# A change to a kernel

A Trainium2 kernel in Tile. Each change is traced through the code before it is run; then its result is given, and at the end why.

## The reference

~~~python
import jax, jax.numpy as jnp
from jax import lax
import numpy as np
D_MODEL = 1024
BATCH = 1
SEQ = 1024
DEPTH = 1
CHUNK = 64
Q_BLOCK = 128
A_HEADS = 8
A_HEAD_DIM = D_MODEL // 16
A_WIDTH = A_HEADS * A_HEAD_DIM
POOL_WINDOWS = (2, 4, 8, 16)
POOL_GROUPS = len(POOL_WINDOWS)
POOL_WIDTH = D_MODEL // 4
POOL_GROUP_DIM = POOL_WIDTH // POOL_GROUPS
CONV_WIDTH = D_MODEL // 4
CONV_K = 3
N_BRANCH = 3
MIX_WIDTH = A_WIDTH + POOL_WIDTH + CONV_WIDTH
D_FF = 4 * D_MODEL
RMS_EPS = 1e-6
NEG_INF = -1e30
IN_COLS = 3 * A_WIDTH + A_HEADS + POOL_WIDTH + 3 * CONV_WIDTH + N_BRANCH * D_MODEL
kernel_name = 'hybrid_fox_pool_conv_block'
def rmsnorm(x, g):
    xf = x.astype(jnp.float32)
    y = xf * lax.rsqrt(jnp.mean(xf * xf, axis=-1, keepdims=True) + RMS_EPS)
    return (y * g.astype(jnp.float32)).astype(x.dtype)
def forgetting_attention(q, k, v, f_logit):
    b, s, h, dh = q.shape
    q = q.transpose(0, 2, 1, 3)
    k = k.transpose(0, 2, 1, 3)
    v = v.transpose(0, 2, 1, 3)
    log_f = jax.nn.log_sigmoid(f_logit.astype(jnp.float32))
    cum_f = jnp.cumsum(log_f, axis=1).transpose(0, 2, 1)
    scale = dh ** -0.5
    outs = []
    for i in range(s // Q_BLOCK):
        qs, qe = i * Q_BLOCK, (i + 1) * Q_BLOCK
        qb = q[:, :, qs:qe]
        kb = k[:, :, :qe]
        vb = v[:, :, :qe]
        logits = jnp.einsum('bhqd,bhkd->bhqk', qb, kb).astype(jnp.float32) * scale
        logits = logits + cum_f[:, :, qs:qe, None] - cum_f[:, :, None, :qe]
        causal = jnp.arange(qs, qe)[:, None] >= jnp.arange(qe)[None, :]
        logits = jnp.where(causal[None, None], logits, NEG_INF)
        p = jax.nn.softmax(logits, axis=-1).astype(v.dtype)
        outs.append(jnp.einsum('bhqk,bhkd->bhqd', p, vb))
    o = jnp.concatenate(outs, axis=2)
    return o.transpose(0, 2, 1, 3).reshape(b, s, h * dh)
def pool_mixer(u, w_pool, pool_scale):
    b, s, _ = u.shape
    uf = u.astype(jnp.float32)
    cs = jnp.cumsum(uf, axis=1)
    groups = []
    for g, w in enumerate(POOL_WINDOWS):
        sl = slice(g * POOL_GROUP_DIM, (g + 1) * POOL_GROUP_DIM)
        cs_g = cs[..., sl]
        lagged = jnp.pad(cs_g, ((0, 0), (w, 0), (0, 0)))[:, :s]
        count = jnp.minimum(jnp.arange(1, s + 1, dtype=jnp.float32), float(w))
        groups.append((cs_g - lagged) / count[None, :, None] - uf[..., sl])
    p = jnp.stack(groups, axis=2).astype(u.dtype)
    y = jnp.einsum('bsgc,gcd->bsgd', p, w_pool).reshape(b, s, POOL_WIDTH)
    return y * pool_scale
def short_conv(h, b_gate, c_gate, conv_w):
    u = c_gate * h
    y = lax.conv_general_dilated(
        u, conv_w[:, None, :].astype(u.dtype), window_strides=(1,), padding=[(CONV_K - 1, 0)],
        dimension_numbers=('NWC', 'WIO', 'NWC'), feature_group_count=CONV_WIDTH)
    return b_gate * y
def hybrid_layer(x, c, w_ada, b_ada, g_mix_pre, g_mix_post, g_ff_pre, g_ff_post, w_in, b_f,
                 w_pool, pool_scale, conv_w, w_branch, w_out, w_ff1, w_ff2):
    b, s, d = x.shape
    mod = jax.nn.silu(c) @ w_ada + b_ada
    shift_m, scale_m, gate_m, shift_f, scale_f, gate_f = jnp.split(mod, 6, axis=-1)
    h = rmsnorm(x, g_mix_pre) * (1.0 + scale_m[:, None]) + shift_m[:, None]
    z = h @ w_in
    sizes = [A_WIDTH, A_WIDTH, A_WIDTH, A_HEADS, POOL_WIDTH, CONV_WIDTH, CONV_WIDTH, CONV_WIDTH]
    cuts = [int(v) for v in np.cumsum(sizes)]
    q, k, v, fl, pu, ch, cb, cc, gl = jnp.split(z, cuts, axis=-1)
    heads = (b, s, A_HEADS, A_HEAD_DIM)
    br_a = forgetting_attention(q.reshape(heads), k.reshape(heads), v.reshape(heads), fl + b_f)
    br_b = pool_mixer(pu, w_pool, pool_scale)
    br_c = short_conv(ch, cb, cc, conv_w)
    gates = jax.nn.sigmoid(gl).reshape(b, s, N_BRANCH, d)
    wa = w_branch[:A_WIDTH]
    wb = w_branch[A_WIDTH:A_WIDTH + POOL_WIDTH]
    wc = w_branch[A_WIDTH + POOL_WIDTH:]
    merged = gates[:, :, 0] * (br_a @ wa) + gates[:, :, 1] * (br_b @ wb) + gates[:, :, 2] * (br_c @ wc)
    y = merged @ w_out
    x = x + gate_m[:, None] * rmsnorm(y, g_mix_post)
    h2 = rmsnorm(x, g_ff_pre) * (1.0 + scale_f[:, None]) + shift_f[:, None]
    y2 = jnp.square(jax.nn.relu(h2 @ w_ff1)) @ w_ff2
    return x + gate_f[:, None] * rmsnorm(y2, g_ff_post)
def setup_inputs(seed: int = 0) -> dict:
    key = jax.random.key(seed)
    ks = jax.random.split(key, 20)
    def nrm(k, shape, std):
        return jax.random.normal(k, shape, jnp.float32) * std
    d = D_MODEL
    branch_row_scale = jnp.concatenate([
        jnp.full((A_WIDTH,), A_WIDTH ** -0.5, jnp.float32),
        jnp.full((POOL_WIDTH,), POOL_WIDTH ** -0.5, jnp.float32),
        jnp.full((CONV_WIDTH,), CONV_WIDTH ** -0.5, jnp.float32)])
    return {
        'x': nrm(ks[0], (BATCH, SEQ, d), 1.0),
        'c': nrm(ks[1], (BATCH, d), 1.0),
        'w_ada': nrm(ks[2], (DEPTH, d, 6 * d), 0.5 * d ** -0.5),
        'b_ada': nrm(ks[3], (DEPTH, 6 * d), 0.02),
        'g_mix_pre': 1.0 + nrm(ks[4], (DEPTH, d), 0.05),
        'g_mix_post': 1.0 + nrm(ks[5], (DEPTH, d), 0.05),
        'g_ff_pre': 1.0 + nrm(ks[6], (DEPTH, d), 0.05),
        'g_ff_post': 1.0 + nrm(ks[7], (DEPTH, d), 0.05),
        'w_in': nrm(ks[8], (DEPTH, d, IN_COLS), d ** -0.5),
        'b_f': 3.0 + nrm(ks[9], (DEPTH, A_HEADS), 0.1),
        'w_pool': nrm(ks[10], (DEPTH, POOL_GROUPS, POOL_GROUP_DIM, POOL_GROUP_DIM), POOL_GROUP_DIM ** -0.5),
        'pool_scale': 1.0 + nrm(ks[11], (DEPTH, POOL_WIDTH), 0.1),
        'conv_w': nrm(ks[12], (DEPTH, CONV_K, CONV_WIDTH), CONV_K ** -0.5),
        'w_branch': nrm(ks[13], (DEPTH, MIX_WIDTH, d), 1.0) * branch_row_scale[None, :, None],
        'w_out': nrm(ks[14], (DEPTH, d, d), d ** -0.5),
        'w_ff1': nrm(ks[15], (DEPTH, d, D_FF), d ** -0.5),
        'w_ff2': nrm(ks[16], (DEPTH, D_FF, d), D_FF ** -0.5),
    }
def reference(x, c, w_ada, b_ada, g_mix_pre, g_mix_post, g_ff_pre, g_ff_post, w_in, b_f,
              w_pool, pool_scale, conv_w, w_branch, w_out, w_ff1, w_ff2):
    for l in range(DEPTH):
        x = hybrid_layer(x, c, w_ada[l], b_ada[l], g_mix_pre[l], g_mix_post[l], g_ff_pre[l], g_ff_post[l],
                         w_in[l], b_f[l], w_pool[l], pool_scale[l], conv_w[l], w_branch[l], w_out[l],
                         w_ff1[l], w_ff2[l])
    return x
_drawn_inputs = setup_inputs
def setup_inputs(seed=0):
    import zlib
    import numpy as np
    out = dict(_drawn_inputs(seed))
    spreads = {}
    factors = {'g_mix_post': 3.491,
     'g_ff_pre': 3.494,
     'g_ff_post': 4.117,
     'b_f': 64.0,
     'pool_scale': 3.445}
    for name, (base, spread) in spreads.items():
        noise = np.random.default_rng([zlib.crc32(name.encode()), seed]).standard_normal(out[name].shape)
        drawn = base * np.exp(spread * noise) if base else spread * noise
        out[name] = __import__('jax').numpy.asarray(drawn.astype(out[name].dtype))
    for name, factor in factors.items():
        out[name] = (out[name] * factor).astype(out[name].dtype)
    return out
~~~

## The kernel

This version passes the check below.

~~~python
from contextlib import ExitStack
import concourse.bass as bass
import concourse.tile as tile
from concourse import mybir
from concourse.masks import make_identity
from concourse._compat import with_exitstack
F32 = mybir.dt.float32
F32R = mybir.dt.float32r
BF16 = mybir.dt.bfloat16
AF = mybir.ActivationFunctionType
ALU = mybir.AluOpType
P = 128
S = 1024
D = 1024
KT = D // P
NT = S // P
NH = 8
DH = 64
HALF = 512
DFF = 4096
NF = DFF // P
EPS = 1e-6
NEG = -1e30
VA = 4 * DH + NH
VB = 4 * DH
CHS = (2,) * 14 + (4,)
XE = "GGAAGAVA"
PLAN = {
    0: "h1", 5: "q1 k1", 14: "p0 q2 b1 m0", 22: "p1 q3 m1",
}
ORDER = (0, 2, 3, 1)
DEPTH = 2
ATT = "GGGM"
POOL_SPLIT_END = 20
C_BADA, C_GMPRE, C_GMPOST, C_GFPRE, C_GFPOST, C_PS, C_CW = 0, 48, 56, 64, 72, 80, 82
N_COLS = 88
@with_exitstack
def kernel_body(
    ctx: ExitStack,
    tc: tile.TileContext,
    x: bass.AP,
    c: bass.AP,
    w_ada: bass.AP,
    cols: bass.AP,
    b_f: bass.AP,
    w_in: bass.AP,
    w_va: bass.AP,
    w_vb: bass.AP,
    w_pool: bass.AP,
    w_branch: bass.AP,
    w_out: bass.AP,
    w_ff1: bass.AP,
    w_ff2: bass.AP,
    out: bass.AP,
):
    nc = tc.nc
    V, A, G, T = nc.vector, nc.scalar, nc.gpsimd, nc.tensor
    const = ctx.enter_context(tc.tile_pool(name="const", bufs=1))
    small = ctx.enter_context(tc.tile_pool(name="small", bufs=4))
    big = ctx.enter_context(tc.tile_pool(name="big", bufs=1))
    psum = ctx.enter_context(tc.tile_pool(name="psum", bufs=1, space=bass.MemoryType.PSUM))
    dram = ctx.enter_context(tc.tile_pool(name="dram", bufs=1, space=bass.MemoryType.DRAM))
    BUFS = {"H": 16, "B": 16, "M": 8, "raw": 2, "whi": 2, "wlo": 2, "G": 4}
    PBUFS = {"mm": 3, "s": 2, "pt": 1, "pu": 1, "av": 1}
    two = [False, 0]
    uid = [0]
    def sb(tag, dtype=F32, shape=(P, 1024), name=None):
        uid[0] += 1
        return big.tile(list(shape), dtype, tag=tag, name=f"{name or tag}_{uid[0]}", bufs=BUFS[tag])
    def ps(tag, shape=(P, HALF)):
        if tag == "pt" and two[0]:
            two[1] ^= 1
            tag = ("pt", "pu")[two[1]]
        uid[0] += 1
        return psum.tile(list(shape), F32, tag=tag, name=f"ps_{tag}_{uid[0]}", bufs=PBUFS[tag])
    def f32(ap):
        return ap.bitcast(F32)
    def split(hi, lo, src):
        A.activation(hi, src, AF.Copy)
        V.tensor_tensor(out=lo, in0=src, in1=f32(hi), op=ALU.subtract)
    def pool_split(hi, lo, src):
        G.tensor_scalar(hi, src, 1.0, 0.0, op0=ALU.mult, op1=ALU.add)
        G.tensor_tensor(out=lo, in0=src, in1=f32(hi), op=ALU.subtract)
    def mixed_split(hi, lo, src):
        G.tensor_scalar(hi, src, 1.0, 0.0, op0=ALU.mult, op1=ALU.add)
        with tc.high_priority():
            V.tensor_tensor(out=lo, in0=src, in1=f32(hi), op=ALU.subtract)
    def early_split(hi, lo, src):
        with tc.high_priority():
            A.activation(hi, src, AF.Copy)
        G.tensor_tensor(out=lo, in0=src, in1=f32(hi), op=ALU.subtract)
    def load_w(src, parts=split, tag=None, rtag=None):
        raw = sb(rtag or tag or "raw", name="wr")
        nc.sync.dma_start(raw, src)
        hi = sb(tag or "whi", F32R, name="whi")
        lo = sb(tag or "wlo", F32R, name="wlo")
        parts(hi, lo, raw)
        return hi, lo
    ccol = const.tile([P, KT], F32, name="ccol")
    nc.sync.dma_start(ccol, c)
    x_t = [None] * NT
    def load_x(t):
        x_t[t] = sb("B", name="x")
        nc.sync.dma_start(x_t[t], x[t])
    for t in range(4):
        load_x(t)
    colt = const.tile([P, N_COLS], F32, name="colt")
    nc.sync.dma_start(colt, cols)
    bfb = const.tile([P, NH], F32, name="bfb")
    nc.sync.dma_start(bfb, b_f.broadcast_to([P, NH]))
    zero = const.tile([P, 1], F32, name="zero")
    V.memset(zero, 0.0)
    epst = const.tile([P, 1], F32, name="epst")
    V.memset(epst, 0.25 * EPS)
    misc = sb("B", name="misc")
    ones = misc[:, 0:P]
    V.memset(ones, 1.0)
    ident = const.tile([P, P], F32, name="ident")
    make_identity(nc, ident)
    tri = misc[:, P:2 * P]
    G.memset(tri, 1.0)
    G.affine_select(out=tri, in_=tri, compare_op=ALU.is_ge, fill=0.0, base=0,
                    pattern=[[1, P]], channel_multiplier=-1)
    identb = const.tile([P, P], BF16, name="identb")
    G.tensor_copy(identb, ident)
    maskb = const.tile([P, P], BF16, name="maskb")
    G.memset(maskb, 0.0)
    G.affine_select(out=maskb, in_=maskb, compare_op=ALU.is_ge, fill=NEG, base=0,
                    pattern=[[-1, P]], channel_multiplier=1)
    modc = const.tile([P, 48], F32, name="modc")
    am = const.tile([P, 8], F32, name="am")
    af = const.tile([P, 8], F32, name="af")
    inv = const.tile([P, 2, 16], F32, name="inv")
    for i in range(16):
        G.memset(inv[:, :, i:i + 1], float(i + 1))
    for g in range(4):
        r0 = (g % 2) * 64
        sl = inv[r0:r0 + 64, g // 2, :]
        G.tensor_scalar(sl, sl, float(2 << g), None, op0=ALU.min)
    V.reciprocal(inv, inv)
    sc = const.tile([P, KT], F32, name="sc")
    ec = const.tile([P, KT], F32, name="ec")
    A.activation(ec, ccol, AF.Exp, scale=-1.0)
    sq_i = A.activation(am, ec, AF.Sqrt)
    V.tensor_scalar(sc, ec, 1.0, None, op0=ALU.add)
    V.reciprocal(sc, sc)
    V.tensor_tensor(out=sc, in0=sc, in1=ccol, op=ALU.mult)
    cb = sb("G", name="cb")
    for n in range(2):
        pcb = ps("pt")
        for i in range(4):
            k = 4 * n + i
            T.matmul(pcb[:, i * P:(i + 1) * P], sc[:, k:k + 1].broadcast_to([P, P]), ident, start=True, stop=True)
        cb_i = V.tensor_copy(cb[:, n * HALF:(n + 1) * HALF], pcb)
    wpb = const.tile([P, 2, P], F32, name="wpb")
    G.memset(wpb, 0.0)
    br_d = dram.tile([KT, P, S], F32, name="br_d")
    x2_d = dram.tile([NT, P, D], F32, name="x2_d")
    nck_d = dram.tile([NH, S], F32, name="nck_d")
    gr_d = dram.tile([2, D], F32, name="gr_d")
    cb_d = dram.tile([1, D], F32, name="cb_d")
    cbs = [cb]
    def ada(i, tag):
        w = sb(tag, name="wa")
        nc.sync.dma_start(w, w_ada[i])
        V.tensor_tensor_reduce(out=w, in0=w, in1=cbs[0], scale=1.0, scalar=colt[:, C_BADA + i:C_BADA + i + 1],
                               op0=ALU.mult, op1=ALU.add, accum_out=modc[:, i:i + 1])
    def rstd(ssq, r):
        n = ssq.shape[-1]
        u, w, q = (small.tile([P, n], F32, tag=f"r{i}", name="ru") for i in range(3))
        A.activation(u, ssq, AF.Sqrt, bias=epst, scale=0.25 / D)
        V.tensor_scalar(w, ssq, 0.25 / D, 0.25 * EPS, op0=ALU.mult, op1=ALU.add)
        V.reciprocal(q, u)
        for i in range(n):
            cs = slice(i, i + 1)
            V.scalar_tensor_tensor(out=w[:, cs], in0=w[:, cs], scalar=q[:, cs], in1=u[:, cs],
                                   op0=ALU.mult, op1=ALU.add)
        return V.reciprocal(r, w)
    ssq = const.tile([P, NT], F32, name="ssq")
    rs0 = const.tile([P, NT], F32, name="rs0")
    hT = [[sb("H", F32R, name=f"hT{k}{i}") for i in range(2)] for k in range(KT)]
    wvA = [None] * 4
    wvB = [None] * 4
    fl = const.tile([P, NT, NH], F32, name="fl")
    vS = [None] * NT
    def norm_half(hf):
        sq = sb("B" if hf else "raw", name="sq")
        for t in range(4 * hf, 4 * hf + 4):
            with tc.issue_after(sq_i.ins):
                A.activation(sq, x_t[t], AF.Square, accum_out=ssq[:, t:t + 1])
        after, last_a = cb_i, None
        for t0 in range(4 * hf, 4 * hf + 4, 2):
            with tc.issue_after(after.ins):
                r_i = rstd(ssq[:, t0:t0 + 2], rs0[:, t0:t0 + 2])
            if hf == 0:
                after = r_i
            for t in (t0, t0 + 1):
                r, xt = rs0[:, t:t + 1], x_t[t]
                if XE[t] == "V":
                    i = V.tensor_scalar(xt, xt, r, None, op0=ALU.mult)
                    after = i if hf == 0 else after
                elif XE[t] == "A":
                    last_a = A.activation(xt, xt, AF.Copy, scale=r)
                else:
                    G.tensor_scalar(xt, xt, r, 0.0, op0=ALU.mult, op1=ALU.add)
        return after, last_a
    def hT_half(hf, k):
        p = ps("pt")
        for i in range(4):
            T.transpose(p[:, i * P:(i + 1) * P], x_t[4 * hf + i][:, k * P:(k + 1) * P], ident)
        h = sb("G", name="h32", shape=(P, HALF))
        A.activation(h, p, AF.Identity, bias=modc[:, k:k + 1], scale=am[:, k:k + 1])
        cs = slice(hf * HALF, (hf + 1) * HALF)
        A.activation(hT[k][0][:, cs], h, AF.Copy)
        V.tensor_tensor(out=hT[k][1][:, cs], in0=h, in1=f32(hT[k][0][:, cs]), op=ALU.subtract)
    def v_chain(t, part, tag):
        n = VA if part == 0 else VB
        p = ps(tag)
        tk = slice(t * P, (t + 1) * P)
        for k in range(KT):
            w = (wvA, wvB)[part][k // 2]
            wh, wl = w[:, k % 2, 0, :], w[:, k % 2, 1, :]
            hh, hl = hT[k][0][:, tk], hT[k][1][:, tk]
            T.matmul(p[:, :n], hh, wh, start=(k == 0), stop=False)
            T.matmul(p[:, :n], hh, wl, start=False, stop=False)
            T.matmul(p[:, :n], hl, wh, start=False, stop=(k == KT - 1))
        if part == 0:
            vS[t] = sb("B", F32R, (P, NH, 2, DH), name="vS")
            V.tensor_tensor(out=fl[:, t, :], in0=p[:, VB:VA], in1=bfb, op=ALU.add)
        hs = slice(4 * part, 4 * part + 4)
        pv = p[:, 0:VB].rearrange("p (h d) -> p h d", h=4)
        A.activation(vS[t][:, hs, 0, :], pv, AF.Copy)
        V.tensor_tensor(out=vS[t][:, hs, 1, :], in0=pv, in1=f32(vS[t][:, hs, 0, :]), op=ALU.subtract)
    xv_i, xa_i = norm_half(0)
    uw = [None] * 3
    U_LOADS = {0: (0, 11, pool_split, None), 2: (1, 10, early_split, None), 4: (2, 12, early_split, "B")}
    for k in range(KT):
        with tc.issue_after(xv_i.ins):
            ada(8 + k, "B")
            ada(k, "B")
        V.scalar_tensor_tensor(out=am[:, k:k + 1], in0=modc[:, 8 + k:9 + k], scalar=1.0,
                               in1=colt[:, C_GMPRE + k:C_GMPRE + k + 1], op0=ALU.add, op1=ALU.mult)
        if k % 2 == 0:
            wvA[k // 2] = sb("M", F32R, (P, 2, 2, VA), name="wva")
        raw = sb("raw", name="wvr", shape=(P, VA))
        nc.sync.dma_start(raw, w_va[k])
        pool_split(wvA[k // 2][:, k % 2, 0, :], wvA[k // 2][:, k % 2, 1, :], raw)
        hT_half(0, k)
        if k in U_LOADS:
            with tc.issue_after(xa_i.ins):
                i, m, parts, tag = U_LOADS[k]
                uw[i] = load_w(w_in[m], parts, tag, "B")
    def load_wvb(k2):
        raw = sb("raw", name="wvr", shape=(P, 2, VB))
        nc.sync.dma_start(raw, w_vb[k2])
        wvB[k2] = sb("M", F32R, (P, 2, 2, VB), name="wvb")
        (split if k2 % 2 else pool_split)(wvB[k2][:, :, 0, :], wvB[k2][:, :, 1, :], raw)
    for i in (0, 2):
        load_x(4 + i)
        load_x(5 + i)
        load_wvb(i)
        load_wvb(i + 1)
    nc.sync.dma_start(cb_d, cb[0:1, :])
    for g in range(4):
        r0 = (g % 2) * 64
        nc.sync.dma_start(wpb[r0:r0 + 64, g // 2, r0:r0 + 64], w_pool[g])
    def gemm_T(wts, rhs, ks, hf, tag):
        p = ps(tag)
        cs = slice(hf * HALF, (hf + 1) * HALF)
        wh, wl = wts
        n = len(ks)
        for i, (kw, kr) in enumerate(ks):
            a, b = wh[:, kw * P:(kw + 1) * P], wl[:, kw * P:(kw + 1) * P]
            r0, r1 = rhs[kr][0][:, cs], rhs[kr][1][:, cs]
            T.matmul(p, a, r0, start=(i == 0), stop=False)
            T.matmul(p, a, r1, start=False, stop=False)
            T.matmul(p, b, r0, start=False, stop=(i == n - 1))
        return p
    K8 = [(k, k) for k in range(KT)]
    def conv_taps(m, u, y, hf):
        cw = [colt[:, C_CW + 3 * m + j:C_CW + 3 * m + j + 1] for j in range(3)]
        a, b = hf * HALF, (hf + 1) * HALF
        V.tensor_scalar(y[:, a:b], u[:, a:b], cw[2], None, op0=ALU.mult)
        for d in (1, 2):
            lo = max(a, d)
            V.scalar_tensor_tensor(out=y[:, lo:b], in0=u[:, lo - d:b - d], scalar=cw[2 - d], in1=y[:, lo:b],
                                   op0=ALU.mult, op1=ALU.add)
    def conv0_half(hf):
        cs = slice(hf * HALF, (hf + 1) * HALF)
        A.activation(cu0[:, cs], gemm_T(uw[1], hT, K8, hf, "s"), AF.Copy)
        V.tensor_tensor(out=cu0[:, cs], in0=gemm_T(uw[0], hT, K8, hf, "av"), in1=cu0[:, cs], op=ALU.mult)
        pb = gemm_T(uw[2], hT, K8, hf, "pu")
        conv_taps(0, cu0, cy0, hf)
        V.tensor_tensor(out=cy0[:, cs], in0=pb, in1=cy0[:, cs], op=ALU.mult)
    for t, tag in zip(range(4), ("mm", "mm", "mm", "s")):
        v_chain(t, 0, tag)
    cu0 = sb("G", name="cu")
    cy0 = sb("B", name="cy")
    conv0_half(0)
    norm_half(1)
    for t, tag in zip(range(4), ("mm", "mm", "mm", "s")):
        if t == 3:
            two[0] = True
            hT_half(1, 0)
            hT_half(1, 1)
        v_chain(t, 1, tag)
    for k in range(2, KT):
        hT_half(1, k)
    for t, tag in zip(range(4, 8), ("mm", "mm", "mm", "s")):
        v_chain(t, 0, tag)
    conv0_half(1)
    nc.sync.dma_start(br_d[6], cy0)
    for t, tag in zip(range(4, 8), ("mm", "mm", "mm", "s")):
        v_chain(t, 1, tag)
    NFL = NT * NH
    flat = fl.rearrange("p t h -> p (t h)")
    e1, s1, s2, q1, lff, pre_f = (misc[:, 256 + i * NFL:256 + (i + 1) * NFL] for i in range(6))
    ncr = misc[:, 640:640 + P]
    V.tensor_scalar(s1, flat, -1.0, None, op0=ALU.mult)
    V.tensor_tensor(out=s1, in0=s1, in1=flat, op=ALU.min)
    A.activation(e1, s1, AF.Exp)
    V.tensor_scalar(s1, e1, 2.0, None, op0=ALU.add)
    V.reciprocal(s1, s1)
    V.tensor_tensor(out=s1, in0=s1, in1=e1, op=ALU.mult)
    V.tensor_tensor(out=s2, in0=s1, in1=s1, op=ALU.mult)
    V.tensor_scalar(q1, s2, 2.0 / 17, 2.0 / 15, op0=ALU.mult, op1=ALU.add)
    for d in (13, 11, 9, 7, 5, 3, 1):
        V.tensor_tensor(out=q1, in0=q1, in1=s2, op=ALU.mult)
        V.tensor_scalar(q1, q1, 2.0 / d, None, op0=ALU.add)
    V.tensor_tensor(out=q1, in0=q1, in1=s1, op=ALU.mult)
    lf = lff.rearrange("p (t h) -> p t h", h=NH)
    V.tensor_scalar(lff, flat, 0.0, None, op0=ALU.min)
    V.tensor_tensor(out=lff, in0=lff, in1=q1, op=ALU.subtract)
    pre = pre_f.rearrange("p (t h) -> p t h", h=NH)
    V.memset(pre[:, 0, :], 0.0)
    for t in range(1, NT):
        V.tensor_tensor(out=pre[:, t, :], in0=pre[:, t - 1, :], in1=lf[:, t - 1, :], op=ALU.add)
    pc = ps("av")
    T.matmul(pc[:, :NFL], tri, lff, start=True, stop=False)
    T.matmul(pc[:, :NFL], ones, pre_f, start=False, stop=True)
    cum = const.tile([P, NT, NH], F32, name="cum")
    V.tensor_copy(cum.rearrange("p t h -> p (t h)"), pc[:, :NFL])
    pr = ps("pt")
    T.transpose(pr[:NFL, :P], cum.rearrange("p t h -> p (t h)"), ident)
    V.tensor_scalar(ncr[:NFL], pr[:NFL, :P], -1.0, None, op0=ALU.mult)
    nc.sync.dma_start(nck_d.rearrange("h (t k) -> t h k", k=P), ncr[:NFL, :])
    def proj(m, evac):
        wts = load_w(w_in[m], mixed_split if m < POOL_SPLIT_END else split)
        for hf in range(2):
            evac(gemm_T(wts, hT, K8, hf, "mm"), hf, slice(hf * HALF, (hf + 1) * HALF))
    A0, B0 = slice(0, 64), slice(64, 128)
    def qk_pair(p):
        QS = [sb("M", F32R, name="qs") for _ in range(2)]
        KH = [sb("M", F32R, name="kh") for _ in range(2)]
        KL = sb("M", F32R, name="kl")
        def ev_q(pp, hf, cs):
            for h, (own, oth) in enumerate(((A0, B0), (B0, A0))):
                A.activation(QS[h][own, cs], pp[own], AF.Copy, scale=0.125)
                V.scalar_tensor_tensor(out=QS[h][oth, cs], in0=pp[own], scalar=0.125,
                                       in1=f32(QS[h][own, cs]), op0=ALU.mult, op1=ALU.subtract)
        def ev_k(pp, hf, cs):
            for h, (own, oth) in enumerate(((A0, B0), (B0, A0))):
                A.activation(KH[h][own, cs], pp[own], AF.Copy)
                G.tensor_scalar(KH[h][oth, cs], f32(KH[h][own, cs]), 1.0, 0.0, op0=ALU.mult, op1=ALU.add)
                V.tensor_tensor(out=KL[own, cs], in0=pp[own], in1=f32(KH[h][own, cs]), op=ALU.subtract)
        proj(2 * p, ev_q)
        proj(2 * p + 1, ev_k)
        return QS, KH, KL
    br_sb = {}
    last_pe = [None]
    def att_scores(hd, cq, QS, KH, KL, nck):
        h = hd % 2
        own = (A0, B0)[h]
        Pt = []
        for i in (2 * cq, 2 * cq + 1):
            L = (i + 1) * P
            if cq < 2:
                if i % 2 == 0:
                    pk = sb("B", name="prob", shape=(P, 2, HALF))
                pr_ = pk[:, i % 2, :]
            else:
                pr_ = sb("B", name="prob")
            mn = small.tile([P, 1], F32, tag="mn", name="mn")
            qs = slice(i * P, (i + 1) * P)
            npc = (L + HALF - 1) // HALF
            for pc_ in range(npc):
                c0 = pc_ * HALF
                n = min(HALF, L - c0)
                nn = max(n, 256)
                s = ps("s")
                last = pc_ == npc - 1
                T.matmul(s[:, :nn], QS[h][:, qs], KH[h][:, c0:c0 + nn], start=True, stop=False)
                T.matmul(s[:, :nn], QS[h][own, qs], KL[own, c0:c0 + nn], start=False, stop=not last)
                if last:
                    T.matmul(s[:, n - P:n], identb, maskb, start=False, stop=True)
                V.tensor_tensor_reduce(out=pr_[:, c0:c0 + n], in0=s[:, :n], in1=nck[:, c0:c0 + n],
                                       scale=-1.0, scalar=(3e38 if pc_ == 0 else mn),
                                       op0=ALU.add, op1=ALU.min, accum_out=mn)
            cq_ = cum[:, i, hd:hd + 1]
            V.scalar_tensor_tensor(out=mn, in0=mn, scalar=cq_, in1=cq_, op0=ALU.subtract, op1=ALU.add)
            sm = small.tile([P, 1], F32, tag="sm", name="sm")
            A.activation(pr_[:, :L], pr_[:, :L], AF.Exp, bias=mn, scale=-1.0, accum_out=sm)
            V.reciprocal(sm, sm)
            G.tensor_scalar(pr_[:, :L], pr_[:, :L], sm, 0.0, op0=ALU.mult, op1=ALU.add)
            Pt.append(pr_)
        return Pt
    def att_values(hd, cq, Pt, att):
        own = (A0, B0)[hd % 2]
        av = ps("av")
        nj = 2 * cq + 2
        for j0 in range(0, nj, 2):
            diag = j0 == nj - 2
            pt = ps("pt")
            PT = sb("B", F32R, (P, 2, HALF), name="PT")
            o0 = P if diag else 0
            if diag:
                G.tensor_scalar(PT[:, :, 0:P], zero.unsqueeze(2).broadcast_to([P, 2, P]), 1.0, 0.0, op0=ALU.mult, op1=ALU.add)
            offs = [256 * (1 - jj if diag else jj) for jj in range(2)]
            for jj in range(2):
                for qq in range(2):
                    o = offs[jj] + qq * P
                    if o >= o0:
                        T.transpose(pt[:, o:o + P], Pt[qq][:, (j0 + jj) * P:(j0 + jj + 1) * P], ident)
            split(PT[:, 0, o0:], PT[:, 1, o0:], pt[:, o0:])
            for jj in range(2):
                j = j0 + jj
                st = vS[j][:, hd, :, :].rearrange("p a d -> p (a d)")
                for pp in range(2):
                    last_pe[0] = T.matmul(av[:, :256], st, PT[:, pp, offs[jj]:offs[jj] + 256],
                             start=(j == 0 and pp == 0), stop=(j == nj - 1 and pp == 1))
        tmp = small.tile([64, 256], F32, tag="t256", name="avt", bufs=2)
        A.activation(tmp, av[B0, :256], AF.Copy)
        V.tensor_tensor(out=att[own, cq * 256:(cq + 1) * 256], in0=av[A0, :256], in1=tmp, op=ALU.add)
    def load_nck(hd):
        nck = sb("B", name="nck")
        nc.sync.dma_start(nck, nck_d[hd:hd + 1, :].broadcast_to([P, S]))
        return nck
    def pool_unit(m):
        u, sA, sB = sb("G", name="pu"), sb("G", name="psa"), sb("B", name="psb")
        proj(8 + m, lambda pp, hf, cs: A.activation(u[:, cs], pp, AF.Copy))
        src, cur = u, sA
        sums = {}
        for g in range(2 * m + 2):
            w = 1 << g
            V.tensor_copy(cur[:, 0:w], src[:, 0:w])
            V.tensor_tensor(out=cur[:, w:], in0=src[:, w:], in1=src[:, :S - w], op=ALU.add)
            sums[g] = cur
            src, cur = cur, (sB if cur is sA else sA)
        pm = sums[2 * m]
        for r in range(2):
            g = 2 * m + r
            rows = slice(r * 64, r * 64 + 64)
            sm_, o_ = sums[g][rows], pm[rows]
            V.tensor_tensor(out=o_[:, 0:16], in0=sm_[:, 0:16], in1=inv[rows, m, :], op=ALU.mult)
            V.tensor_tensor(out=o_[:, 0:16], in0=o_[:, 0:16], in1=u[rows, 0:16], op=ALU.subtract)
            V.scalar_tensor_tensor(out=o_[:, 16:], in0=sm_[:, 16:], scalar=1.0 / (2 << g),
                                   in1=u[rows, 16:], op0=ALU.mult, op1=ALU.subtract)
        return m, pm, sums[2 * m + 1]
    def pool_map(m, pm, o):
        for hf in range(2):
            cs = slice(hf * HALF, (hf + 1) * HALF)
            pp = ps("mm")
            with tc.issue_after(last_pe[0].ins):
                T.matmul(pp, wpb[:, m, :], pm[:, cs], start=True, stop=True)
            A.activation(o[:, cs], pp, AF.Copy, scale=colt[:, C_PS + m:C_PS + m + 1])
        nc.sync.dma_start(br_d[4 + m], o)
    def conv_unit(m):
        u = sb("G", name="cu")
        y = sb("G", name="cy")
        def ev_h(pp, hf, cs):
            A.activation(u[:, cs], pp, AF.Copy)
        def ev_c(pp, hf, cs):
            V.tensor_tensor(out=u[:, cs], in0=pp, in1=u[:, cs], op=ALU.mult)
        def ev_b(pp, hf, cs):
            conv_taps(m, u, y, hf)
            V.tensor_tensor(out=y[:, cs], in0=pp, in1=y[:, cs], op=ALU.mult)
        last = lambda: (proj(12 + 3 * m, ev_b), nc.sync.dma_start(br_d[6 + m], y))
        return [lambda: proj(10 + 3 * m, ev_h), lambda: proj(11 + 3 * m, ev_c), last]
    def gate(j, b):
        sg_ = sb("G", name="sig")
        proj(16 + 3 * j + b, lambda pp, hf, cs: A.activation(sg_[:, cs], pp, AF.Sigmoid))
        return sg_
    ada_rest = list(range(16, 48))
    def more_ada(n):
        for _ in range(n):
            if ada_rest:
                ada(ada_rest.pop(0), "M")
    conv1, pools = [], []
    def conv1_unit(i):
        if not conv1:
            conv1.extend(conv_unit(1))
        conv1[i]()
    acts = {
        "p0": lambda: pools.append(pool_unit(0)),
        "p1": lambda: pools.append(pool_unit(1)),
        "h1": lambda: conv1_unit(0),
        "k1": lambda: conv1_unit(1),
        "b1": lambda: conv1_unit(2),
        "m0": lambda: pool_map(*pools.pop(0)),
        "m1": lambda: pool_map(*pools.pop(0)),
    }
    for p in (1, 2, 3):
        acts[f"q{p}"] = lambda p=p: qk.update({p: qk_pair(p)})
    qk = {0: qk_pair(0)}
    att, nck, pend = {}, {}, []
    def flush():
        hd, cq, Pt = pend.pop(0)
        p = hd // 2
        att_values(hd, cq, Pt, att[p])
        if hd % 2 == 1 and cq == ORDER[-1]:
            if p == 3:
                br_sb[p] = att[p]
            else:
                nc.sync.dma_start(br_d[p], att[p])
    for hd in range(NH):
        p = hd // 2
        if hd % 2 == 0:
            att[p] = sb(ATT[p], name="att")
        nck = load_nck(hd)
        for n, cq in enumerate(ORDER):
            Pt = att_scores(hd, cq, *qk[p], nck)
            pend.append((hd, cq, Pt))
            if len(pend) > DEPTH:
                flush()
            for a in PLAN.get(4 * hd + n, "").split():
                acts[a]()
    while pend:
        flush()
    def mod_rows():
        for k in range(KT):
            V.scalar_tensor_tensor(out=af[:, k:k + 1], in0=modc[:, 32 + k:33 + k], scalar=1.0,
                                   in1=colt[:, C_GFPRE + k:C_GFPRE + k + 1], op0=ALU.add, op1=ALU.mult)
        for i, (g0, c0) in enumerate(((16, C_GMPOST), (40, C_GFPOST))):
            gc = const.tile([P, 8], F32, name=f"gc{i}")
            V.tensor_tensor(out=gc, in0=modc[:, g0:g0 + 8], in1=colt[:, c0:c0 + 8], op=ALU.mult)
            pg = ps("pt")
            T.transpose(pg[:8, :P], gc, ident)
            gr = sb("G", shape=(8, P), name="gr")
            V.tensor_copy(gr, pg[:8, :P])
            nc.sync.dma_start(gr_d[i:i + 1, :].rearrange("o (j p) -> (o j) p", p=P), gr)
    br = [None] * KT
    def load_br(k):
        if k in br_sb:
            raw = br_sb[k]
        else:
            raw = sb("M", name="brr")
            nc.sync.dma_start(raw, br_d[k])
        hi, lo = sb("B", F32R, name="brh"), sb("B", F32R, name="brl")
        split(hi, lo, raw)
        br[k] = (hi, lo)
    cb2 = sb("M", name="cb2")
    nc.sync.dma_start(cb2, cb_d.broadcast_to([P, D]))
    cbs[0] = cb2
    mg = []
    KB = {0: [(k, k) for k in range(4)], 1: [(4, 4), (5, 5)], 2: [(6, 6), (7, 7)]}
    BT = {1: ("s", "s"), 2: ("pt", "pt"), 0: ("av", "s")}
    for j in range(KT):
        sig = {b: gate(j, b) for b in (1, 2, 0)}
        if j == 0:
            for k in (4, 5, 6, 7, 0, 1, 2, 3):
                load_br(k)
        wts = load_w(w_branch[j])
        m = sb("M", name="mg")
        tmp = sb("G", name="mt")
        for hf, b in [(h, b) for b in (1, 2, 0) for h in (0, 1)] if j == KT - 1 else [(h, b) for h in (0, 1) for b in (1, 2, 0)]:
            cs = slice(hf * HALF, (hf + 1) * HALF)
            pp = gemm_T(wts, br, KB[b], hf, BT[b][hf])
            o = m if b == 1 else tmp
            V.tensor_tensor(out=o[:, cs], in0=pp, in1=sig[b][:, cs], op=ALU.mult)
            if b != 1:
                V.tensor_tensor(out=m[:, cs], in0=m[:, cs], in1=tmp[:, cs], op=ALU.add)
        mg.append(m)
        if j < 4:
            more_ada(8)
        if j == 4:
            mod_rows()
    wo = []
    for k in range(KT):
        raw = sb("raw" if k < 2 else "B", name="wor")
        nc.sync.dma_start(raw, w_out[k])
        hi, lo = sb("H", F32R, name="woh"), sb("H", F32R, name="wol")
        split(hi, lo, raw)
        wo.append((hi, lo))
    gmb = sb("G", name="gmb")
    nc.sync.dma_start(gmb, gr_d[0:1, :].broadcast_to([P, D]))
    ssy = const.tile([P, NT, 2], F32, name="ssy")
    ssy1 = const.tile([P, NT], F32, name="ssy1")
    rsy = const.tile([P, NT], F32, name="rsy")
    ss2 = const.tile([P, NT], F32, name="ss2")
    rs2 = const.tile([P, NT], F32, name="rs2")
    h2T = [None] * KT
    def out_tile(t):
        tk = slice(t * P, (t + 1) * P)
        xt = sb("raw" if (t // 2) % 2 == 0 else "G", name="x2")
        nc.sync.dma_start(xt, x[t])
        mh = sb("whi", F32R, (P, KT, P), name="mh")
        ml = sb("wlo", F32R, (P, KT, P), name="ml")
        for k in range(KT):
            A.activation(mh[:, k, :], mg[k][:, tk], AF.Copy)
            V.tensor_tensor(out=ml[:, k, :], in0=mg[k][:, tk], in1=f32(mh[:, k, :]), op=ALU.subtract)
        pss = []
        yt = sb("G", name="yt")
        for n in range(2):
            p = ps("mm" if t % 2 == 0 else "s")
            ns = slice(n * HALF, (n + 1) * HALF)
            for k in range(KT):
                T.matmul(p, mh[:, k, :], wo[k][0][:, ns], start=(k == 0), stop=False)
                T.matmul(p, mh[:, k, :], wo[k][1][:, ns], start=False, stop=False)
                T.matmul(p, ml[:, k, :], wo[k][0][:, ns], start=False, stop=(k == KT - 1))
            A.activation(yt[:, ns], p, AF.Square, accum_out=ssy[:, t, n:n + 1])
            pss.append(p)
        V.tensor_tensor(out=ssy1[:, t:t + 1], in0=ssy[:, t, 0:1], in1=ssy[:, t, 1:2], op=ALU.add)
        rstd(ssy1[:, t:t + 1], rsy[:, t:t + 1])
        for n in range(2):
            ns = slice(n * HALF, (n + 1) * HALF)
            y = yt[:, ns]
            V.scalar_tensor_tensor(out=y, in0=pss[n], scalar=rsy[:, t:t + 1], in1=gmb[:, ns],
                                   op0=ALU.mult, op1=ALU.mult)
            V.tensor_tensor(out=xt[:, ns], in0=xt[:, ns], in1=y, op=ALU.add)
        nc.sync.dma_start(x2_d[t], xt)
        A.activation(yt, xt, AF.Square, accum_out=ss2[:, t:t + 1])
        rstd(ss2[:, t:t + 1], rs2[:, t:t + 1])
        V.tensor_scalar(xt, xt, rs2[:, t:t + 1], None, op0=ALU.mult)
        return xt
    def h2T_pair(tp, xs):
        for k0 in range(0, KT, 2):
            p = ps("pt")
            for kk in range(2):
                for i in range(2):
                    o = kk * 256 + i * P
                    T.transpose(p[:, o:o + P], xs[i][:, (k0 + kk) * P:(k0 + kk + 1) * P], ident)
            for kk in range(2):
                k = k0 + kk
                if h2T[k] is None:
                    h2T[k] = (sb("B", F32R, name="h2h"), sb("B", F32R, name="h2l"))
                cs = slice(tp * 256, (tp + 1) * 256)
                hi, lo = h2T[k][0][:, cs], h2T[k][1][:, cs]
                h = small.tile([P, 256], F32, tag="t256", name="h2t", bufs=2)
                A.activation(h, p[:, kk * 256:(kk + 1) * 256], AF.Identity,
                             bias=modc[:, 24 + k:25 + k], scale=af[:, k:k + 1])
                V.tensor_copy(hi, h)
                V.tensor_tensor(out=lo, in0=h, in1=f32(hi), op=ALU.subtract)
    pairs = []
    for tp in range(4):
        x0 = out_tile(2 * tp)
        if tp:
            h2T_pair(tp - 1, pairs[tp - 1])
        pairs.append((x0, out_tile(2 * tp + 1)))
    yacc = [None] * NT
    gfb = sb("G", name="gfb")
    nc.sync.dma_start(gfb, gr_d[1:2, :].broadcast_to([P, D]))
    ssf = const.tile([P, NT, 3], F32, name="ssf")
    rsf = const.tile([P, NT], F32, name="rsf")
    def ff1(f, wts, u, hf):
        cs = slice(hf * HALF, (hf + 1) * HALF)
        p = gemm_T(wts, h2T, K8, hf, "mm")
        r = sb("G", name="fr", shape=(P, HALF))
        A.activation(r, p, AF.Relu)
        V.tensor_tensor(out=r, in0=r, in1=r, op=ALU.mult)
        split(u[0][:, cs], u[1][:, cs], r)
    f0 = 0
    for ch, n_f in enumerate(CHS):
        fs = range(f0, f0 + n_f)
        f0 += n_f
        last = f0 == NF
        us, w2 = [], []
        if ch == 0:
            w1 = [load_w(w_ff1[f], split, "M") for f in fs[:2]]
            us = [(sb("H", F32R, name="uh"), sb("H", F32R, name="ul")) for f in fs[:2]]
            ff1(0, w1[0], us[0], 0)
            h2T_pair(3, pairs[3])
            ff1(1, w1[1], us[1], 0)
            ff1(0, w1[0], us[0], 1)
            ff1(1, w1[1], us[1], 1)
        for f in fs[len(us):]:
            w1f = load_w(w_ff1[f])
            us.append((sb("H", F32R, name="uh"), sb("H", F32R, name="ul")))
            for hf in range(2):
                ff1(f, w1f, us[-1], hf)
        for f in fs:
            raw = sb("raw", name="w2r")
            nc.sync.dma_start(raw, w_ff2[f])
            hi, lo = sb("H", F32R, name="w2h"), sb("H", F32R, name="w2l")
            split(hi, lo, raw)
            w2.append((hi, lo))
        for t in range(NT):
            tk = slice(t * P, (t + 1) * P)
            if ch == 0:
                yacc[t] = sb("M", name="yacc")
            tail = last and t == NT - 1
            if last:
                xt, sq, yl = sb("B", name="x2r"), sb("B", name="sq"), sb("B", name="yl")
                nc.sync.dma_start(xt, x2_d[t])
            for n, (a, b) in enumerate(((0, 512), (512, 768), (768, 1024)) if tail else ((0, 512), (512, 1024))):
                ns = slice(a, b)
                pf = ps(("s", "s", "av")[(2 * t + n) % 3])
                p = pf[:, :b - a]
                for i in range(n_f):
                    T.matmul(p, us[i][0][:, tk], w2[i][0][:, ns], start=(i == 0), stop=False)
                    T.matmul(p, us[i][0][:, tk], w2[i][1][:, ns], start=False, stop=False)
                    T.matmul(p, us[i][1][:, tk], w2[i][0][:, ns], start=False, stop=(i == n_f - 1))
                ya = yacc[t][:, ns]
                if ch == 0:
                    A.activation(ya, p, AF.Copy)
                else:
                    V.tensor_tensor(out=ya, in0=ya, in1=p, op=ALU.add)
                if last:
                    A.activation(sq[:, ns], ya, AF.Square, accum_out=ssf[:, t, n:n + 1])
                    E = V if tail and n == 2 else G
                    E.tensor_tensor(out=yl[:, ns], in0=ya, in1=gfb[:, ns], op=ALU.mult)
                    if n:
                        V.tensor_tensor(out=ssf[:, t, 0:1], in0=ssf[:, t, 0:1], in1=ssf[:, t, n:n + 1], op=ALU.add)
            if last:
                rstd(ssf[:, t, 0:1], rsf[:, t:t + 1])
                for n in range(2):
                    ns = slice(n * HALF, (n + 1) * HALF)
                    V.scalar_tensor_tensor(out=yl[:, ns], in0=yl[:, ns], scalar=rsf[:, t:t + 1], in1=xt[:, ns],
                                           op0=ALU.mult, op1=ALU.add)
                    nc.sync.dma_start(out[0, tk, ns], yl[:, ns])
_INS = ["x", "c", "w_ada", "cols", "b_f", "w_in", "w_va", "w_vb", "w_pool", "w_branch", "w_out", "w_ff1", "w_ff2"]
_OUTS = [((1, 1024, 1024), "float32")]
def _layout(np, inp):
    a = {k: np.asarray(v) for k, v in inp.items()}
    def colv(v, n):
        return v.reshape(n, P).T
    def mtile(w, c0):
        return w.reshape(-1, P, w.shape[-1])[:, :, c0:c0 + P].transpose(1, 0, 2).reshape(P, -1)
    w_in = a["w_in"][0]
    starts = []
    for p in range(4):
        starts += [p * P, 512 + p * P]
    starts += [1544, 1544 + P]
    for m in range(2):
        starts += [1800 + m * P, 2312 + m * P, 2056 + m * P]
    for j in range(KT):
        starts += [2568 + b * 1024 + j * P for b in (0, 1, 2)]
    wr = w_in.reshape(KT, P, -1)
    cols = [colv(a["b_ada"][0], 48), colv(a["g_mix_pre"][0], 8), colv(a["g_mix_post"][0], 8),
            colv(a["g_ff_pre"][0], 8), colv(a["g_ff_post"][0], 8), colv(a["pool_scale"][0], 2),
            a["conv_w"][0].reshape(3, 2, P).transpose(2, 1, 0).reshape(P, 6)]
    return {
        "x": a["x"].reshape(NT, P, D),
        "c": a["c"].reshape(KT, P).T,
        "w_ada": a["w_ada"][0].reshape(D, 48, P).transpose(1, 2, 0),
        "cols": np.concatenate(cols, axis=1),
        "b_f": a["b_f"],
        "w_in": np.stack([mtile(w_in, s) for s in starts]),
        "w_va": np.concatenate([wr[:, :, 1024:1280], wr[:, :, 1536:1544]], axis=2),
        "w_vb": wr[:, :, 1280:1536].reshape(4, 2, P, VB).transpose(0, 2, 1, 3),
        "w_pool": a["w_pool"][0],
        "w_branch": np.stack([mtile(a["w_branch"][0], j * P) for j in range(KT)]),
        "w_out": a["w_out"][0].reshape(KT, P, D),
        "w_ff1": np.stack([mtile(a["w_ff1"][0], f * P) for f in range(NF)]),
        "w_ff2": a["w_ff2"][0].reshape(NF, P, D),
    }
def kernel(**inputs):
    import numpy as _np
    import concourse.bacc as _bacc
    import concourse.tile as _tile
    from concourse import mybir as _mybir
    from concourse.bass_utils import run_bass_kernel_spmd as _run
    nc = _bacc.Bacc("TRN2", target_bir_lowering=False, num_devices=1)
    laid = _layout(_np, inputs)
    arrays, args = {}, []
    for name in _INS:
        a = _np.ascontiguousarray(laid[name])
        arrays[f"in_{name}_dram"] = a
        args.append(nc.dram_tensor(f"in_{name}_dram", a.shape, _mybir.dt.from_np(a.dtype), kind="ExternalInput").ap())
    for i, (shape, dtype) in enumerate(_OUTS):
        dt = _mybir.dt.from_np(_np.dtype(dtype))
        args.append(nc.dram_tensor(f"out_{i}_dram", shape, dt, kind="ExternalOutput").ap())
    with _tile.TileContext(nc) as tc:
        kernel_body(tc, *args)
    r = _run(nc, [arrays], core_ids=[0])
    return r.results[0]["out_0_dram"]
~~~

## The check

Each version is built for the chip and then run in the instruction-level simulator with its race detector on. The run must end, and the outputs must be finite and agree with the reference within bounds. A version can fail by a data race, a semaphore race, a deadlock, NaN or inf, wrong values, a read of memory that it has not written, or a refusal by the build. The simulator fills memory that was never written with NaN and refuses most reads of bytes that still belong to an earlier tile. Tile gives a tile its slot at its first write; tiles of one tag take their slots in the order in which the code first writes them, while other ready work may be reordered; a deadlock over slots is found when the kernel is built.

## Change 1, to the kernel above

~~~diff
--- before.py
+++ after.py
@@ -26,11 +26,11 @@
 CHS = (2,) * 14 + (4,)
 XE = "GGAAGAVA"
 PLAN = {
-    0: "h1", 5: "q1 k1", 14: "p0 q2 b1 m0", 22: "p1 q3 m1",
+    0: "h1", 2: "q1", 4: "k1", 14: "p0 q2 m0", 16: "b1", 22: "p1 q3 m1",
 }
 ORDER = (0, 2, 3, 1)
 DEPTH = 2
-ATT = "GGGM"
+ATT = "GMGM"
 POOL_SPLIT_END = 20
 C_BADA, C_GMPRE, C_GMPOST, C_GFPRE, C_GFPOST, C_PS, C_CW = 0, 48, 56, 64, 72, 80, 82
 N_COLS = 88
@@ -121,11 +121,9 @@
     G.memset(tri, 1.0)
     G.affine_select(out=tri, in_=tri, compare_op=ALU.is_ge, fill=0.0, base=0,
                     pattern=[[1, P]], channel_multiplier=-1)
-    identb = const.tile([P, P], BF16, name="identb")
-    G.tensor_copy(identb, ident)
     maskb = const.tile([P, P], BF16, name="maskb")
     G.memset(maskb, 0.0)
-    G.affine_select(out=maskb, in_=maskb, compare_op=ALU.is_ge, fill=NEG, base=0,
+    G.affine_select(out=maskb, in_=maskb, compare_op=ALU.is_ge, fill=-NEG, base=0,
                     pattern=[[-1, P]], channel_multiplier=1)
     modc = const.tile([P, 48], F32, name="modc")
     am = const.tile([P, 8], F32, name="am")
@@ -382,6 +380,8 @@
                 pr_ = sb("B", name="prob")
             mn = small.tile([P, 1], F32, tag="mn", name="mn")
             qs = slice(i * P, (i + 1) * P)
+            nckd = small.tile([P, P], F32, tag="nckd", name="nckd", bufs=1)
+            V.tensor_tensor(out=nckd, in0=nck[:, qs], in1=maskb, op=ALU.add)
             npc = (L + HALF - 1) // HALF
             for pc_ in range(npc):
                 c0 = pc_ * HALF
@@ -390,12 +390,15 @@
                 s = ps("s")
                 last = pc_ == npc - 1
                 T.matmul(s[:, :nn], QS[h][:, qs], KH[h][:, c0:c0 + nn], start=True, stop=False)
-                T.matmul(s[:, :nn], QS[h][own, qs], KL[own, c0:c0 + nn], start=False, stop=not last)
+                T.matmul(s[:, :nn], QS[h][own, qs], KL[own, c0:c0 + nn], start=False, stop=True)
+                parts = [(0, n, nck[:, c0:c0 + n])]
                 if last:
-                    T.matmul(s[:, n - P:n], identb, maskb, start=False, stop=True)
-                V.tensor_tensor_reduce(out=pr_[:, c0:c0 + n], in0=s[:, :n], in1=nck[:, c0:c0 + n],
-                                       scale=-1.0, scalar=(3e38 if pc_ == 0 else mn),
-                                       op0=ALU.add, op1=ALU.min, accum_out=mn)
+                    parts = [(0, n - P, nck[:, c0:c0 + n - P])] if n > P else []
+                    parts.append((n - P, n, nckd))
+                for a0, b0, ck in parts:
+                    V.tensor_tensor_reduce(out=pr_[:, c0 + a0:c0 + b0], in0=s[:, a0:b0], in1=ck,
+                                           scale=-1.0, scalar=(mn if c0 + a0 else 3e38),
+                                           op0=ALU.add, op1=ALU.min, accum_out=mn)
             cq_ = cum[:, i, hd:hd + 1]
             V.scalar_tensor_tensor(out=mn, in0=mn, scalar=cq_, in1=cq_, op0=ALU.subtract, op1=ALU.add)
             sm = small.tile([P, 1], F32, tag="sm", name="sm")
@@ -672,17 +675,20 @@
             ff1(1, w1[1], us[1], 0)
             ff1(0, w1[0], us[0], 1)
             ff1(1, w1[1], us[1], 1)
+        def load_w2(f):
+            raw = sb("raw", name="w2r")
+            nc.sync.dma_start(raw, w_ff2[f])
+            hi, lo = sb("H", F32R, name="w2h"), sb("H", F32R, name="w2l")
+            split(hi, lo, raw)
+            w2.append((hi, lo))
         for f in fs[len(us):]:
             w1f = load_w(w_ff1[f])
             us.append((sb("H", F32R, name="uh"), sb("H", F32R, name="ul")))
             for hf in range(2):
                 ff1(f, w1f, us[-1], hf)
-        for f in fs:
-            raw = sb("raw", name="w2r")
-            nc.sync.dma_start(raw, w_ff2[f])
-            hi, lo = sb("H", F32R, name="w2h"), sb("H", F32R, name="w2l")
-            split(hi, lo, raw)
-            w2.append((hi, lo))
+            load_w2(f)
+        for f in fs[len(w2):]:
+            load_w2(f)
         for t in range(NT):
             tk = slice(t * P, (t + 1) * P)
             if ch == 0:
~~~

### Trace

1. Diff, hunk by hunk.
 - `PLAN`: `q1` moves from step 5 to 2, `k1` from 5 to 4, `b1` from 14 to 16. `ATT` becomes "GMGM": the pair 1 attention tile moves from tag G (4 slots) to tag M (8 slots).
 - Constants: `identb` is removed; `maskb` is filled with `-NEG` = +1e30 instead of -1e30.
 - `att_scores`: new tile `nckd` ([P,P] F32, tag "nckd", one slot) = `nck[:, qs] + maskb`.
 - `att_scores`: the mask matmul goes, the second matmul always has `stop=True`, and the reduce is cut into an undiagonal part and a diagonal part.
 - FF2: weight loads become `load_w2`, interleaved with the ff1 work; tags raw and H.

2. M slots around step 2. Does pair 1 fit? `qk_pair(0)` holds 5 of 8, leaving 3. First writes of pair 1 run QS0, QS1, KH0, KL, KH1, so KL and KH1 need two releases. Pair 0's `QS[0]` and `KH[0]` are last read by step 3's scores (hd 0, cq 1), which come later in the code. Those scores take an "s" bank, a B tile and `nckd`, none of which pair 1 uses: its gemms use "mm", "whi", "wlo" and "raw". B at that point: 8 vS, 1 nck, 4 prob tiles from steps 1 and 2, and one new `pk` make 14 of 16. Step 3 is therefore ready work that can overtake the stalled evacuations and free the slots.

3. M at step 14. Head 2 is finished, so pair 1 holds QS[1], KH[1] and KL; with att[1] that is 4. Pair 2 wants 5, total 9. The ninth (KH1) waits for step 15's scores. Could step 15 wait on `m0`? Step 15 needs one B tile: 8 vS, 1 nck, 1 psb, 4 prob, 1 new, 15 of 16. It does not need psb's slot, so no cycle closes. att[1] leaves at step 17; at step 22 pair 3 sees 3 + 5 = 8. It fits.

4. G with `b1` at 16. Conv `u` is live from step 0, att[0] leaves by step 9, the pool unit at 14 takes two: three slots. `y` at 16 makes four at most; att[2] starts at step 18. At step 22: att[2] plus two. No shortage follows.

5. Splits of the reduce.
 - i = 0: L = 128, n = 128, so only (0, 128, nckd), seed 3e38 because `c0 + a0` is 0.
 - i = 3: n = 512: (0, 384) seed 3e38, then (384, 512) seed `mn`.
 - i = 4: piece 0 full; piece 1 has n = 128, only the diagonal, seed `mn` since c0 = 512.
 - i = 7: piece 1 is (0, 384), then the diagonal at columns 896 to 1024.
 Every column of `pr_[:, :L]` is written and `mn` is seeded before it is read. The diagonal columns equal `qs`, so `nck[:, qs]` is the right slice.

6. Legality. `nckd` is VectorE with F32 and BF16 SBUF inputs; each reduce has one PSUM input and one SBUF tensor. The Trainium skill allows at most one PSUM tensor input on VectorE, which holds. `identb` has no remaining reader. `nckd` adds 512 B per partition and `identb` returned 256 B. The group now ends at the second matmul; the skill says `last_mm` has no effect of its own.

7. The mask's sign. What does `scale=-1.0` apply to? The mask used to enter through PSUM, `s` + (-1e30), and the reduce with `scale=-1.0` turned it into +1e30: ignored by the `min`, then killed by `AF.Exp` with `scale=-1.0`. Now the mask enters through in1. If the scale multiplies the sum, the entry is -(s + nck + 1e30) = -1e30. If it multiplies in0 alone, it is -s + nck + 1e30, which still masks.

8. Which reading do the printed lines support? `lff` is log sigmoid, `cum` its prefix sum, and `ncr` is `-1.0` times `cum`, so nck = -cum_k. The reference logit is s + cum_q - cum_k; its negation, less the row constant, is -s + cum_k = -(s + nck). That needs the scale on the sum. The `mn` line agrees: `mn - cq_` is -(max + cum_q) only when mn = -max(s - cum_k). A check of the caveat: `b_f` is about 192, so log sigmoid is essentially 0 and cum is near 0; the passing values alone would not expose a wrong sign on nck. The evidence is the algebra of two independent lines, and the Trainium skill does not say how this instruction applies its scale.

9. Followed through with the scale on the sum, query row r of a diagonal block. `affine_select` keeps 0 where r - col >= 0 and fills +1e30 where col > r. For r = 0, 127 columns hold about -1e30 (s and nck vanish in rounding). `mn` becomes -1e30. Exp computes exp(1e30 - 1e30) = 1 on those future columns and exp(-1e30) = 0 on permitted ones. `sm` is 127 and the row averages future values. For r = 64, 63 future columns take all the weight. Only r = 127 stays right. Everything stays finite: the sums are at least 1, so no reciprocal of zero arises.

10. FF2. Chunk 0: `us` already has 2 entries, so the first loop is empty and `fs[len(w2):]` loads both. Middle chunk: two ff1/w2 pairs, then an empty slice. Last: four of each, 8 + 8 = 16 H tiles, exactly `BUFS["H"]`; the preceding chunk's tiles are released by its own earlier matmuls. The index pairing of `us[i]` and `w2[i]` is unchanged.

11. Weighing. The slot moves in steps 2 and 3 depend on overtaking but close without a cycle, and no unordered access appears. The sign of `fill=-NEG` inverts the causal mask on every diagonal block by the sign convention that `nck` and `mn` show; this would be met on every schedule, in nearly every row. The forecast is finite but wrong attention, with the remaining doubt resting on where the scale is applied.

Verdict before the run: it gives wrong values (chance of passing: 24 in 100).

### Result

The version gave wrong values.

~~~text
output 0 (1, 1024, 1024): relative error 6.163e-02 (under 2e-2 is asked for); farthest at (0, 0, 238): 2.1699025630950928 for -5.438727378845215
~~~

## Trying a fix

Steps 7 to 9 found it. The element (0, 0, 238) lies in token 0, row r = 0 of step 9, where 127 future columns share the weight; 2.17 stands for -5.44. Only `fill=-NEG` set it off, and `maskb` has no other reader.

~~~diff
--- before.py
+++ after.py
@@ -124,5 +124,5 @@
     maskb = const.tile([P, P], BF16, name="maskb")
     G.memset(maskb, 0.0)
-    G.affine_select(out=maskb, in_=maskb, compare_op=ALU.is_ge, fill=-NEG, base=0,
+    G.affine_select(out=maskb, in_=maskb, compare_op=ALU.is_ge, fill=NEG, base=0,
                     pattern=[[-1, P]], channel_multiplier=1)
     modc = const.tile([P, 48], F32, name="modc")
~~~

With `fill=NEG` a future column gives -(s + nck - 1e30) = +1e30: `min` passes over it, and `AF.Exp` with `scale=-1.0` turns it into 0. Permitted columns keep a mask of 0. Row 0 still has its own column, so `sm` stays positive. No tile, slot or instruction changes, and the run already ended without a race or deadlock. The remaining risk is a second value fault hidden by the first; the slices and seeds in step 5 speak against one. Chance of passing: 95 in 100.

The patched version passed the check.

The run confirms the reading: with the sign turned back, the values agree within the bounds (the patched version was not run on a chip). The patch cures the fault with one constant. It adds no order and gives up only the changed fill sign; the split reduce, the dropped mask matmul, the `PLAN` and `ATT` moves and `load_w2` all stay. They passed together, and no run tested any of them alone.

## Why change 1 failed

The rule that decides is the code's own sign convention: the reduce negates the sum of both inputs, so a mask in either of them must be negative before the scale in order to lose the `min`. It follows from nck = -cum set beside the reference's logit, and the runs bear it out. Before the change, `NEG` entered the PSUM sum on that same side of the negation. The error is arithmetic, so a chip would compute the same wrong attention (not run there).

The trace in hindsight. Step 9 decided it, on the sign reading prepared in steps 7 and 8. Step 8 is wrong to count the `mn` line as a second piece of evidence: that line subtracts `cq_` and adds it back through `in1=cq_`, so up to rounding it leaves `mn` as it was and would read the same wherever the scale is applied. Step 5 holds on the reduce pieces for i = 0, 3, 4 and 7, and step 9 on the 127 and 63 future columns for rows 0 and 64. The result settles step 7's open doubt: `-s + nck + 1e30` would still have masked, so the scale applies to the sum. The patched version keeps the `PLAN`, `ATT` and `load_w2` changes and passes, which agrees with the closures in steps 2, 3, 4 and 10.

To carry over. When an additive mask moves from a PSUM matmul to an operand of a reduce with `scale=-1.0`, follow one masked element through the scale, the `min` and the exponential to see whether its sign still excludes it.
